# A change to a kernel

A Trainium2 kernel in raw Bass. Each change is traced through the code before it is run; then its result is given, and at the end why.

## The inputs

From the reference program:

~~~python
D_MODEL = 1024
BATCH = 1
SEQ = 1024
DEPTH = 1
DEC_BATCH = 8
DEC_SEQ = 4
PAST_LEN = 256
PAGE_SIZE = 128
SSM_WIDTH = D_MODEL // 2
SSM_GROUP_CH = 16
N_SSM_GROUPS = SSM_WIDTH // SSM_GROUP_CH
SSM_STATE = 64
HEAD_DIM = 64
HEADS_PER_GROUP = D_MODEL // 256
WINDOWS = (128, 512, 2048)
DILATIONS = (1, 4, 16)
N_ATTN_GROUPS = len(WINDOWS)
ATTN_QKV_WIDTH = N_ATTN_GROUPS * HEADS_PER_GROUP * HEAD_DIM
ATTN_OUT_WIDTH = HEADS_PER_GROUP * HEAD_DIM
IN_PROJ_WIDTH = SSM_WIDTH + 3 * ATTN_QKV_WIDTH
N_EXPERT_GROUPS = 4
EXPERTS_PER_GROUP = 8
N_EXPERTS = N_EXPERT_GROUPS * EXPERTS_PER_GROUP
TOP_K_IN_GROUP = 2
EXPERT_FF = D_MODEL // 4
RMS_EPS = 1e-6
NEG_INF = -1e30
kernel_name = "hybrid_s5_dilated_attn_hmoe_step"
~~~

The reference program's inputs, by name, type and shape:

~~~text
x_prompt: float32 [1, 1024, 1024]
x_sample: float32 [8, 4, 1024]
cache_k_w128: float32 [1, 8, 128, 4, 64]
cache_v_w128: float32 [1, 8, 128, 4, 64]
cache_k_w512: float32 [1, 8, 256, 4, 64]
cache_v_w512: float32 [1, 8, 256, 4, 64]
cache_k_w2048: float32 [1, 8, 256, 4, 64]
cache_v_w2048: float32 [1, 8, 256, 4, 64]
state_ssm_re: float32 [1, 8, 32, 64]
state_ssm_im: float32 [1, 8, 32, 64]
c_prompt: float32 [1, 1024]
c_sample: float32 [8, 1024]
w_ada: float32 [1, 1024, 6144]
b_ada: float32 [1, 6144]
g_norm_mix: float32 [1, 1024]
g_norm_ffn: float32 [1, 1024]
g_final: float32 [1024]
w_in: float32 [1, 1024, 2816]
ssm_a_re: float32 [1, 32, 64]
ssm_a_im: float32 [1, 32, 64]
ssm_b_re: float32 [1, 32, 64, 16]
ssm_b_im: float32 [1, 32, 64, 16]
ssm_c_re: float32 [1, 32, 16, 64]
ssm_c_im: float32 [1, 32, 16, 64]
ssm_log_step: float32 [1, 32]
ssm_d: float32 [1, 512]
w_glu: float32 [1, 512, 512]
w_br_ssm: float32 [1, 512, 1024]
w_br_attn: float32 [1, 256, 1024]
w_mgate: float32 [1, 1024, 2048]
b_mgate: float32 [1, 2048]
w_out: float32 [1, 1024, 1024]
w_router_grp: float32 [1, 1024, 4]
b_router_grp: float32 [1, 4]
w_router_exp: float32 [1, 1024, 32]
b_router_exp: float32 [1, 32]
w_exp_gate: float32 [1, 32, 1024, 256]
w_exp_up: float32 [1, 32, 1024, 256]
w_exp_down: float32 [1, 32, 256, 1024]
~~~

## The kernel

This version passes the check below. Parts that the changes do not touch are left out, as marked.

~~~python
import math
from contextlib import ExitStack
import numpy as np
import concourse.bass as bass
from concourse import mybir
ALU = mybir.AluOpType
ACT = mybir.ActivationFunctionType
AX = mybir.AxisListType
F32 = mybir.dt.float32
I32 = mybir.dt.int32
U32 = mybir.dt.uint32
P = 128
D = 1024
KT = D // P
SEQ = 1024
DEC_B, DEC_T = 8, 4
NS = DEC_B * DEC_T
N = SEQ + NS
TT = SEQ // P
NT = TT + 1
CH = 3
CW = N // CH
HEADS, HD = 4, 64
GROUPS = 3
DIL = (1, 4, 16)
WIN = (128, 512, 2048)
PAST = 256
SSM_W, SSM_G, SSM_C, SSM_S = 512, 32, 16, 64
SP2 = SSM_G // 2
L = 8
# ... lines 31 to 43 left out
NEG = -1e30
RING = 4
WB = 256
def rows_of(t):
    return P if t < TT else NS
class Counted:
    def __init__(self, sem):
        self.sem, self.n = sem, 0
    def step(self, eng, ins):
        self.n += 1
        ins.then_inc(self.sem, 1)
        eng.wait_ge(self.sem, self.n)
def build(nc, I, O, scratch):
    ctx = ExitStack()
    with ctx:
        def sb(name, shape, dt=F32, stack=ctx):
            return stack.enter_context(nc.sbuf_tensor(name, shape, dt))
        front_sems = []
        def sem(name):
            if front_sems is not None:
                s = nc.alloc_semaphore(name)
                front_sems.append(s)
                return s
            return ctx.enter_context(nc.semaphore(name))
        ident = sb("ident", [P, P])
        band_mask = sb("band_mask", [P, 2 * P])
        pair_mask = sb("pair_mask", [P, P])
        dec_mask = [sb(f"dec_mask{g}", [P, (128, 256, 64)[g] + NS]) for g in range(GROUPS)]
# ... lines 72 to 74 left out
        q_new = sb("q_new", [P, 6, NS])
        k_new = sb("k_new", [P, 6, NS])
        v_new = sb("v_new", [NS, 3 * WB])
        h_t = sb("h_t", [P, KT * N])
        ring = sb("ring", [P, RING, KT * WB])
        u_rows = sb("u_rows", [P, SSM_G, L, SSM_C])
        big = sb("big", [P, 19584])
        q_t = big[:, 0:6336].rearrange("p (c n) -> p c n", c=6)
        k_t = big[:, 6336:12672].rearrange("p (c n) -> p c n", c=6)
        v_rows = big[:, 12672:18816].rearrange("p (g t c) -> p g t c", g=GROUPS, t=TT)
        ht3 = h_t[:, :].rearrange("p (k n) -> p k n", k=KT)
        psum = ctx.enter_context(nc.psum_tensor("psum", [P, 8, 512], F32))
        bank = [psum[:, i, :] for i in range(8)]
# ... lines 88 to 96 left out
        in_blk = [("q", b) for b in range(3)] + [("k", b) for b in range(3)] + [("v", b) for b in range(3)]
        order = ada_blk[:8]
# ... lines 99 to 104 left out
        U_AT = [max(n for n in range(len(order)) if n % RING == 2 + w) for w in range(2)]
        SQ = WB // 4
        def samples_product(out, w, k):
            for x in range(4):
                m = nc.tensor.matmul(out[NS * x:NS * x + NS, 0:SQ], ht3[:, k, SEQ:N], w[:, k, SQ * x:SQ * (x + 1)],
                                     start=(k == 0), stop=(k == KT - 1))
            return m
        def block_src(kind, b):
            w, c = (w_ada, b * WB) if kind == "ada" else (w_in, IN_COL[kind] + b * WB)
            return w[:, c:c + WB].rearrange("(k p) c -> p k c", p=P)
        units = [("x", t, hf) for t in range(NT) for hf in range(2)]
        first_unit, last_unit = {}, {}
# ... lines 117 to 131 stand in the diff
        s_unit, s_ev = sem("unit_in_psum"), {"dve": sem("unit_copied_dve"), "act": sem("unit_copied_act")}
        s_ada, s_ac, s_adt, s_modv = (sem("ada_block_in_psum"), sem("ada_block_copied"), sem("ada_rows_turned"),
                                      sem("modulation_ready"))
        s_ct, s_cv = sem("cond_transposed"), sem("cond_copied")
        s_sig, s_silu, s_ssq, s_ms, s_sqrt, s_xn = (sem("cond_sigmoid"), sem("cond_silu"), sem("square_sums"),
                                                     sem("mean_square"), sem("root_ready"), sem("x_normed"))
        s_hmd, s_hma = sem("channels_modulated_dve"), sem("channels_modulated_act")
# ... lines 139 to 141 left out
        s_ksl = sem("k_rows_stored")
        s_vin, s_vready, s_vout = sem("vector_bias_loaded"), sem("vectors_ready"), sem("vectors_stored")
        with ExitStack() as st:
            part = sb("ada_parts", [1 + DEC_B, 4, WB], stack=st)
            wide = sb("ada_wide", [P, WB], stack=st)
# ... lines 147 to 151 left out
            ssq = sb("ssq", [P, NT], stack=st)
            rstd = sb("rstd", [P, NT], stack=st)
            iq = sb("iq", [P, 256], I32, stack=st)
            ip = sb("ip", [P, 4], I32, stack=st)
            fq = sb("fq", [P, 4, 256], stack=st)
# ... lines 157 to 168 stand in the diff
                return bank[6 if paired(b) and b % 2 else 7][:, 0:WB]
            with nc.Block() as block:
                @block.sync
                def _(sp):
                    sp.dma_start(c_rows[0:1, :], I["c_prompt"]).then_inc(s_small, 16)
# ... lines 174 to 179 left out
                        sp.dma_start(xr[:, 4 * i:4 * i + 4, :],
                                     I["x_prompt"][0, 4 * i * P:4 * (i + 1) * P].rearrange("(t p) d -> p t d", p=P)).then_inc(s_xrow[i], 16)
                    sp.dma_start(xr[0:NS, TT, :], I["x_sample"].rearrange("b t d -> (b t) d")).then_inc(s_xrow[1], 16)
                    for n, blk in enumerate(order):
                        if n >= RING:
# ... lines 185 to 190 stand in the diff
                            sp.dma_start(ring[:, n % RING, :], w_ada[n * P:(n + 1) * P, 0:2 * D]).then_inc(s_w[n % RING], 16)
                            continue
                        sp.dma_start(ring[:, n % RING, :].rearrange("p (k c) -> p k c", k=KT),
                                     block_src(*blk)).then_inc(s_w[n % RING], 16)
                    for w in range(2):
                        kind, b = order[U_AT[w]]
                        assert kind == "ada" and U_AT[w] % RING == 2 + w
                        sp.wait_ge(s_ada, b + 1)
                        sp.dma_start(ring[:, 2 + w, :].rearrange("p (k c) -> p k c", k=KT), block_src("u", w)).then_inc(s_w[2 + w], 16)
                @block.gpsimd
                def _(pool):
# ... lines 202 to 205 left out
                    nc.gpsimd.iota(iq[:, :], pattern=[[1, 256]], base=0, channel_multiplier=0).then_inc(s_iota, 1)
                    nc.gpsimd.iota(ip[:, 0:1], pattern=[[0, 1]], base=0, channel_multiplier=1).then_inc(s_iota, 1)
                    pool.wait_ge(s_adt, 1)
                    pool.wait_ge(s_ssq, 2)
                    pool.dma_start(vec, I["b_ada"][0:1, 2 * D:6 * D].to_broadcast([1 + DEC_B, 4 * D])).then_inc(s_vin, 16)
                    pool.dma_start(g_vec, I["g_norm_ffn"][0:1, :].to_broadcast([1 + DEC_B, D])).then_inc(s_vin, 16)
                    def store_vector(v):
                        pool.wait_ge(s_vready, v + 1)
                        cols = slice(v * D, (v + 1) * D)
                        pool.dma_start(scratch["vector_p"][:, cols], vec[0:1, cols]).then_inc(s_vout, 16)
# ... lines 216 to 236 stand in the diff
                    pe.wait_ge(s_id, 1)
                    pe.wait_ge(s_small, 96)
                    pe.wait_ge(s_silu, 1)
                    for k in range(KT):
                        nc.tensor.transpose(bank[0][:, 16 * k:16 * k + 9], c_rows[:, k * P:(k + 1) * P],
                                            ident[0:9, 0:9])
                    nc.tensor.transpose(bank[0][:, 256:336], p_rows[:, :], ident[0:80, 0:80]).then_inc(s_ct, 1)
                    pe.wait_ge(s_cv, 2)
                    def ada(n, b):
                        pe.wait_ge(s_w[n % RING], 16 * (n // RING + 1))
                        w = ring[:, n % RING, :].rearrange("p (k c) -> p k c", k=KT)
                        pe.wait_ge(s_ac, b - 1 if paired(b) and b > 8 else b)
                        for k in range(KT):
                            m = nc.tensor.matmul(ada_bank(b)[32 * (k % 4):32 * (k % 4) + 32, :], c_t[:, k, :], w[:, k, :],
                                                 start=(k < 4), stop=(k >= 4))
                        m.then_inc(s_ada, 1)
                    def ada_channels(k):
                        pe.wait_ge(s_w[k % RING], 16 * (k // RING + 1))
                        for x in range(4):
                            m = nc.tensor.matmul(bank[7][32 * x:32 * x + 32, :], c_t[:, k, :], ring[:, k % RING, 512 * x:512 * (x + 1)],
                                                 start=(k == 0), stop=(k == KT - 1))
                        m.then_inc(s_ada, 1)
                    def turn_ada():
                        pe.wait_ge(s_ac, KT)
                        for i in range(4):
# ... lines 262 to 268 stand in the diff
                            pe.wait_ge(s_xn, t + 1)
                            for hf in range(2):
                                e = 2 * t + hf
                                bank_free(e)
                                r = rows_of(t)
                                for k in range(4):
                                    m = nc.tensor.transpose(bank[e % NB][:, k * P:k * P + r],
                                                            xr[0:r, t, (4 * hf + k) * P:(4 * hf + k + 1) * P],
                                                            ident[0:r, 0:r])
                                m.then_inc(s_unit, 1)
# ... lines 279 to 289 left out
                    def channel_ready(k):
                        if k % 2 == 0:
                            pe.wait_ge(s_hmd, 2 + k // 2)
                        else:
                            pe.wait_ge(s_hma, 1 + k // 2)
                    def turn_k(m0):
# ... lines 296 to 303 stand in the diff
                        for c in range(2):
# ... lines 305 to 332 stand in the diff
                                bank_free(e)
                                for k in range(KT):
                                    if t == TT:
                                        m = samples_product(bank[e % NB], w, k)
                                        continue
                                    m = nc.tensor.matmul(bank[e % NB][:, 0:WB], token_cols(b, t, ht3[:, k, :]), w[:, k, :],
                                                         start=(k == 0), stop=(k == KT - 1))
                                m.then_inc(s_unit, 1)
                                e += 1
                def copy_unit(e, u, eng, nceng):
                    kind, a, b = u
                    src = bank[e % NB]
                    s = s_ev[owner[e]]
                    dve = owner[e] == "dve"
                    def copy(dst, view):
# ... lines 348 to 357 stand in the diff
                    else:
                        copy(v_rows[:, a, b, :], src[:, 0:WB]).then_inc(s, 1)
                @block.scalar
                def _(act):
# ... lines 362 to 365 left out
                    for part, tiles in enumerate((range(4), range(4, NT))):
# ... lines 367 to 373 left out
                        cols = slice(tiles[0], tiles[-1] + 1)
                        nc.scalar.activation(rstd[:, cols], ssq[:, cols], ACT.Sqrt).then_inc(s_sqrt, 1)
                    for e, u in enumerate(units):
                        if u[0] != "x" and units[e - 1][0] == "x":
                            act.wait_ge(s_modv, 2)
                            act.wait_ge(s_ev["dve"], evac_count(2 * NT - 2))
                            act.wait_ge(s_ev["act"], evac_count(2 * NT - 1))
# ... lines 381 to 386 stand in the diff
                        if u[0] == "x":
                            _, t, hf = u
                            r = rows_of(t)
                            nc.scalar.activation(ht3[:, 4 * hf:4 * hf + 4, t * P:t * P + r],
                                                 bank[e % NB].rearrange("p (k n) -> p k n", k=4)[:, :, 0:r], ACT.Copy).then_inc(s_ev["act"], 1)
# ... lines 392 to 394 left out
                def _(dve):
# ... lines 396 to 405 left out
                    def copy_ada(b):
                        dve.wait_ge(s_ada, b + 1)
                        V.tensor_copy(wide[:, :], ada_bank(b)).then_inc(s_ac, 1)
                        dve.wait_ge(s_ac, b + 1)
                        for x in range(4):
                            m = V.tensor_copy(part[:, x, :], wide[32 * x:32 * x + 1 + DEC_B, :])
                        c.step(dve, m)
                        if b == 8:
                            dve.wait_ge(s_vin, 32)
                        cols = slice((b - 8) * WB, (b - 7) * WB)
                        c.step(dve, V.tensor_tensor(part[:, 0:2, :], part[:, 0:2, :], part[:, 2:4, :], ALU.add))
                        c.step(dve, V.tensor_tensor(part[:, 0, :], part[:, 0, :], part[:, 1, :], ALU.add))
                        c.step(dve, V.tensor_tensor(vec[:, cols], vec[:, cols], part[:, 0, :], ALU.add))
                        if 16 <= b < 20:
                            c.step(dve, V.scalar_tensor_tensor(out=vec[:, cols], in0=vec[:, cols], scalar=1.0,
                                                               in1=g_vec[:, (b - 16) * WB:(b - 15) * WB], op0=ALU.add, op1=ALU.mult))
                        if b % 4 == 3:
                            dve.sem_inc(s_vready, 1)
# ... lines 424 to 432 left out
                    def copy_turned(units_):
                        for e in units_:
                            if owner[e] != "dve":
                                continue
                            _, t, hf = units[e]
                            r = rows_of(t)
# ... lines 439 to 448 stand in the diff
                    dve.wait_ge(s_adt, 1)
                    turned_ada = bank[6].rearrange("p (c x q) -> p x c q", c=4, x=4)
                    for x in range(2):
                        m = V.tensor_tensor(mod_t[:, 4 * x:4 * x + 4, :], turned_ada[:, x, :, 0:9],
                                            prm_t[:, 4 * x:4 * x + 4].unsqueeze(2).to_broadcast([P, 4, 9]), ALU.add)
                    m.then_inc(s_modv, 1)
# ... lines 455 to 461 left out
                    dve.sem_inc(s_modv, 1)
                    dve.wait_ge(s_ev["act"], evac_count(2 * NT - 1))
                    dve.wait_ge(s_ev["dve"], evac_count(2 * NT - 2))
                    h_s = ht3[:, :, SEQ:N].rearrange("p k (b t) -> p k b t", t=DEC_T)
                    per_seq = [P, KT, DEC_B, DEC_T]
                    c.step(dve, V.tensor_tensor(h_s, h_s, gain1[:, :, 1:9].unsqueeze(3).to_broadcast(per_seq), ALU.mult))
                    V.tensor_tensor(h_s, h_s, mod_t[:, 0:8, 1:9].unsqueeze(3).to_broadcast(per_seq), ALU.add).then_inc(s_hmd, 1)
# ... lines 469 to 523 stand in the diff
                            copy_k(job_at[e])
                        if u[0] == "x" or owner[e] != "dve":
# ... lines 526 to 538 stand in the diff
        kb_before = [sum(nkb[:u]) for u in range(len(att) + 1)]
        NU = len(att)
        def place(rows, g, t):
            if g == 0:
                return rows[t * P:(t + 1) * P]
            if g == 1:
                return rows[512 * (t // 4) + t % 4:512 * (t // 4 + 1):4]
            return rows[t:SEQ:8]
        c_rows4 = big[:, 18816:19328].rearrange("p (a c) -> p a c", a=4)
        h_rows4 = big[:, 19328:19584].rearrange("p (a c) -> p a c", a=2)
# ... lines 549 to 558 left out
        ATT_UNITS = NU - U_UNITS
        s_uu, s_uc = sem("u_unit_in_psum"), sem("u_unit_copied")
        def wait_pt_copied(eng, x):
            eng.wait_ge(s_pta if x % 2 == 0 else s_ptd, x // 2 + 1)
        with ExitStack() as st:
# ... lines 564 to 570 left out
            with nc.Block() as block:
                @block.gpsimd
                def _(pool):
# ... lines 574 to 580 left out
                    for g in range(GROUPS):
                        for t in range(TT):
                            dst = O[f"pv{g}"][0, 0].rearrange("s h d -> s (h d)")
# ... lines 584 to 586 left out
                            elif g == 1:
                                if t < 4:
                                    continue
                                dst = dst.rearrange("(i r) c -> r i c", r=4)[t % 4]
                            else:
                                dst = dst.rearrange("(i r) c -> r i c", r=8)[t]
                            pool.dma_start(dst, v_rows[:, g, t, :]).then_inc(s_vst, 16)
                            total += 1
                        dst = O[f"sv{g}"][0].rearrange("b t h d -> (b t) (h d)")
                        pool.dma_start(dst, v_new[:, g * WB:(g + 1) * WB]).then_inc(s_vst, 16)
# ... lines 597 to 600 left out
                def _(pe):
                    def scores(u):
# ... lines 603 to 605 left out
                        for h in range(HEADS):
                            par, k2 = h % 2, h // 2
                            lo = HD * par
# ... lines 609 to 629 left out
                    def u_unit(i):
                        b, t = i // NT, i % NT
                        pe.wait_ge(s_w[2 + b], 16 * (U_AT[b] // RING + 2))
# ... lines 633 to 679 left out
                def _(dve):
                    V = nc.vector
                    for i in range(NU + 1):
# ... lines 683 to 698 left out
                        if i < U_UNITS:
# ... lines 700 to 705 left out
                            else:
                                V.tensor_copy(u_rows[:, 16 * b:16 * b + 16, t, :],
                                              bank[7][:, 0:WB].rearrange("p (g c) -> p g c", c=SSM_C)).then_inc(s_uc, 1)
# ... lines 709 to 717 left out
                def _(act):
                    A = nc.scalar
                    for i in range(NU + 2):
# ... lines 721 to 731 left out
                        if 1 <= i <= NU:
                            for x in range(kb_before[i - 1], kb_before[i]):
                                if x % 2 == 0:
# ... lines 735 to 737 left out
                                    A.activation(pt_sb[:, (i - 1) % 2, x - kb_before[i - 1], :, :],
                                                 bank[4].rearrange("p (s c) -> p s c", s=HEADS), ACT.Copy).then_inc(s_pta, 1)
                        if i >= 2:
                            u = i - 2
                            act.wait_ge(s_pv, u + 1)
                            A.activation(o_sb[:, u % OB, :, 0:HD], bank[6][:, 0:WB].rearrange("p (h d) -> p h d", h=HEADS),
                                         ACT.Copy).then_inc(s_o, 1)
                        if U_UNITS <= i < NU:
# ... lines 746 to 752 left out
                            act.dma_start(scratch["gates"][u // 3, :, u % 3 * CW:(u % 3 + 1) * CW], g_att[:, u % GB, :]).then_inc(s_gst[u % GB], 16)
                            if u == ATT_UNITS - 1:
                                act.dma_start(ring[:, 0, :].rearrange("p (k c) -> p k c", k=KT),
                                              I["w_mgate"][0][:, 2 * WB:3 * WB].rearrange("(k p) c -> p k c", p=P)).then_inc(s_gw[0], 16)
                @block.sync
                def _(sp):
# ... lines 759 to 763 left out
                    for u, (g, t) in enumerate(att):
# ... lines 765 to 770 left out
                        dst = place(scratch["att_rows"].rearrange("n g h d -> n g (h d)")[:, g, :], g, t)
# ... lines 772 to 838 left out
        with ExitStack() as st:
# ... lines 840 to 847 left out
            s2 = sb("s2", [P, 288], stack=st)
# ... lines 849 to 866 left out
            with nc.Block() as block:
                @block.sync
                def _(sp):
                    def load_cache(src, dst, s, g):
                        rows = src[0].rearrange("n s h d -> n s (h d)")
# ... lines 872 to 930 left out
                def _(pe):
                    T_ = nc.tensor
                    done = [ATT_UNITS]
# ... lines 934 to 959 left out
                    for g in range(GROUPS):
# ... lines 961 to 975 left out
                        for nn in range(DEC_B):
                            for h in range(HEADS):
                                hp, lo = h // 2, 64 * (h % 2)
                                T_.matmul(bank[2][h * NS:(h + 1) * NS, 0:DK[g]], q_z[lo:lo + 64, hp, nn * NS:(nn + 1) * NS],
                                          kv[lo:lo + 64, nn, hp, :], start=(nn == 0), stop=(nn == DEC_B - 1))
                        for h in range(HEADS):
                            hp, lo = h // 2, 64 * (h % 2)
# ... lines 983 to 1017 left out
                def _(dve):
# ... lines 1019 to 1168 left out
                    lo, tm = tot[0], tot[1]
# ... lines 1170 to 1195 left out
                def _(act):
                    A = nc.scalar
                    done = [ATT_UNITS]
# ... lines 1199 to 1264 left out
        with ExitStack() as st:
# ... lines 1266 to 1278 left out
            with nc.Block() as block:
                @block.sync
                def _(sp):
# ... lines 1282 to 1287 left out
                    for t in range(DEC_T):
                        src = scratch["u_new"].rearrange("(b t) (g c) -> t b g c", t=DEC_T, c=SSM_C)[t]
# ... lines 1290 to 1323 left out
                def _(act):
# ... lines 1325 to 1354 left out
                    for n in range(SP2):
# ... lines 1356 to 1358 left out
                        src = bank[6 + n % 2]
                        src = src[:, 0:272].rearrange("p (i c) -> p i c", i=2)
# ... lines 1361 to 1383 left out
                def _(pe):
# ... lines 1385 to 1410 left out
                    for i in range(8):
                        r, lo = i % 2, 64 * (i % 2)
# ... lines 1413 to 1460 left out
                    for q in range(4):
# ... lines 1462 to 1468 left out
                        for j in range(4):
                            n = 4 * q + j
                            for r in range(2):
                                lo = 64 * r
# ... lines 1473 to 1673 left out
        cap, first, over = (limits[:, i, :] for i in range(3))
# ... lines 1675 to 1700 left out
        def take(*shape):
            n = int(np.prod(shape))
            v = R[:, at[0]:at[0] + n]
            at[0] += n
            if len(shape) == 2:
                v = v.rearrange("p (a b) -> p a b", a=shape[0])
            if len(shape) == 3:
                v = v.rearrange("p (a b c) -> p a b c", a=shape[0], b=shape[1])
            return v
# ... lines 1710 to 1716 left out
        both, earlier = take(NT, NE), take(NT, NE)
# ... lines 1718 to 2529 left out
def kernel(**inputs):
# ... lines 2531 to 2541 left out
    for name, shape in _SCRATCH:
        scratch[name] = nc.dram_tensor("tmp_" + name, shape, F32).ap()
# ... lines 2544 to 2546 left out
~~~

## The check

Each version is built for the chip and then run in the instruction-level simulator with its race detector on. The run must end, and the outputs must be finite and agree with the reference within bounds. A version can fail by a data race, a semaphore race, a deadlock, NaN or inf, wrong values, a read of memory that it has not written, or a refusal by the build. The simulator fills memory that was never written with NaN and refuses most reads of bytes that still belong to an earlier tile. The race detector takes semaphore waits and drains, with what follows from them, as order. Queue order serves between TensorE's matmuls and transposes, except in the row-tile case below; on another engine it does not order a compute instruction's write after an earlier compute instruction's read, whatever the distance. It also counts as data races, when nothing orders them, two engines on one PSUM bank and 32-partition quadrant, reads included; two matmuls from different row tiles of one tiling mode into one bank and quadrant; and two Pool instructions in which different Q7 cores both read or both write the same 16 partitions, the cores being counted from each operand's start partition. A wait on an engine's compute instruction covers its earlier compute instructions. Most reads of SBUF or PSUM bytes last written under another tensor's name are refused, padding included.

## Change 1, to the kernel above

~~~diff
--- before.py
+++ after.py
@@ -117,15 +117,27 @@
         for blk in order:
             first_unit[blk] = len(units)
             kind, b = blk
-            if kind in "qk":
-                units += [(kind, 2 * b + c, n) for c in range(2) for n in range(CH)]
-            elif kind == "v":
+            if kind == "v":
                 units += [(kind, b, t) for t in range(NT)]
             last_unit[blk] = len(units)
         NB = 6
         owner = ["dve" if (e % 2 == 0 or e < 8) else "act" for e in range(len(units))]
         def evac_count(e):
             return sum(1 for i in range(e + 1) if owner[i] == owner[e])
+        QK = in_blk[:6]
+        products = []
+        for g in range(len(QK)):
+            products += [(g, "P1"), (g, "rows")] + ([(g - 1, "P4"), (g - 1, "P3")] if g else []) + [(g, p) for p in ("P5", "P6", "P2", "P7")]
+        products += [(len(QK) - 1, "P4"), (len(QK) - 1, "P3")]
+        nth = {p: i + 1 for i, p in enumerate(products)}
+        HALF = SEQ // 2
+        u_mem = u_rows[:, :, :, :].rearrange("p g j c -> p (g j c)")
+        t_sum = [big[:, 12672 + 2048 * i:14720 + 2048 * i].rearrange("p (k n) -> p k n", k=4) for i in range(3)]
+        t_sum.append(u_mem[:, 0:2048].rearrange("p (k n) -> p k n", k=4))
+        w_sum = u_mem[:, 2048:4096].rearrange("p (i k c) -> p i k c", i=4, k=4)
+        q_srow = big[0:NS, 18816:19584]
+        s_pr, s_pa, s_pd = sem("product_in_psum"), sem("product_taken_act"), sem("product_taken_dve")
+        s_sp0, s_sd = sem("sums_ready_pool"), sem("sums_ready_dve")
         s_id, s_small, s_xrow = sem("identity_ready"), sem("small_loaded"), [sem(f"x_rows_loaded{i}") for i in range(2)]
         s_iota = sem("iota_ready")
         s_w = [sem(f"weights{i}_loaded") for i in range(RING)]
@@ -157,12 +169,32 @@
             fp = sb("fp", [P, 4], stack=st)
             tmpm = sb("tmpm", [P, 256], stack=st)
             krow = sb("krow", [P, 2, WB], stack=st)
+            k_srow = sb("k_sample_rows", [NS, 3 * WB], stack=st)
             xr = big[:, 19584 - NT * D:19584].rearrange("p (t d) -> p t d", t=NT)
             vec = ada_rows[0:1 + DEC_B, :]
             g_vec = sq[0:1 + DEC_B, :]
-            k_jobs = [(g, t) for g in range(GROUPS) for t in range(NT)
-                      if t == TT or t >= TT - min(WIN[g], SEQ) // P]
-            job_at = {last_unit[("k", 2)] + 3 + 3 * n // 2: n for n in range(len(k_jobs))}
+            k_jobs = [(g, t) for g in range(GROUPS) for t in range(TT - min(WIN[g], SEQ) // P, TT)]
+            FIRST_V = 2 * NT
+            job_at = {FIRST_V + 3 + 3 * n // 2: n for n in range(len(k_jobs))}
+            def w_block(g):
+                n = order.index(QK[g])
+                return ring[:, n % RING, :].rearrange("p (k c) -> p k c", k=KT)
+            def block_loaded(eng, g):
+                n = order.index(QK[g])
+                eng.wait_ge(s_w[n % RING], 16 * (n // RING + 1))
+            def sums_of(g):
+                w = w_block(g)
+                a11, a12, a21, a22 = (w[:, 4 * j:4 * j + 4, P * i:P * (i + 1)] for i in range(2) for j in range(2))
+                s1, s2, s3, s4 = (w_sum[:, i] for i in range(4))
+                return [(s1, a21, a22, ALU.add), (s2, s1, a11, ALU.subtract), (s3, a11, a21, ALU.subtract), (s4, a12, s2, ALU.subtract)]
+            def quarter(g, i, j):
+                dst = q_t if QK[g][0] == "q" else k_t
+                return dst[:, 2 * QK[g][1] + i, HALF * j:HALF * (j + 1)]
+            def sample_rows(g):
+                rows = q_srow if QK[g][0] == "q" else k_srow
+                return rows[:, WB * QK[g][1]:WB * (QK[g][1] + 1)]
+            def bank_of(g, x):
+                return bank[3 * (g % 2) + x]
             def paired(b):
                 return b < 20
             def ada_bank(b):
@@ -185,6 +217,8 @@
                             old = order[n - RING]
                             if old[0] == "ada":
                                 sp.wait_ge(s_ada, old[1] + 1)
+                            elif old in QK:
+                                sp.wait_ge(s_pr, nth[QK.index(old), "P3"])
                             else:
                                 sp.wait_ge(s_unit, last_unit[old])
                         if n < KT:
@@ -216,21 +250,29 @@
                         for t in range(DEC_T):
                             pool.dma_start(scratch["vector_s"][:, cols].rearrange("(b t) c -> t b c", t=DEC_T)[t],
                                            vec[1:1 + DEC_B, cols]).then_inc(s_vout, 16)
+                    block_loaded(pool, 0)
+                    done = 0
+                    for out, a, b_, op in sums_of(0):
+                        done += 1
+                        nc.gpsimd.tensor_tensor(out, a, b_, op).then_inc(s_sp0, 1)
+                        pool.wait_ge(s_sp0, done)
+                    pool.wait_ge(s_hmd, 1 + KT // 2)
+                    pool.wait_ge(s_hma, KT // 2)
+                    nc.gpsimd.tensor_tensor(t_sum[2], ht3[:, 4:8, HALF:SEQ], ht3[:, 0:4, HALF:SEQ], ALU.subtract).then_inc(s_sp0, 1)
                     for v in range(3):
                         store_vector(v)
+                    pool.wait_ge(s_pa, 3 * len(QK) - 1)
+                    for g in range(GROUPS):
+                        pool.dma_start(O[f"sk{g}"][0].rearrange("b t h d -> (b t) (h d)"), k_srow[:, g * WB:(g + 1) * WB]).then_inc(s_ksl, 16)
                     out_k = {0: "k0", 1: "k1", 2: "k2"}
                     for n, (g, t) in enumerate(k_jobs):
                         if n == 12:
                             store_vector(3)
                         pool.wait_ge(s_kt_ev, n + 1)
-                        if t < TT:
-                            lo = t - (TT - min(WIN[g], SEQ) // P)
-                            dst = O["p" + out_k[g]][0, 0].rearrange("s h d -> s (h d)")[lo * P:(lo + 1) * P, :]
-                            pool.dma_start(dst, krow[:, n % 2, :]).then_inc(s_ksl, 16)
-                        else:
-                            dst = O["s" + out_k[g]][0].rearrange("b t h d -> (b t) (h d)")
-                            pool.dma_start(dst, krow[0:NS, n % 2, :]).then_inc(s_ksl, 16)
-                        pool.wait_ge(s_ksl, 16 * (n + 1))
+                        lo = t - (TT - min(WIN[g], SEQ) // P)
+                        dst = O["p" + out_k[g]][0, 0].rearrange("s h d -> s (h d)")[lo * P:(lo + 1) * P, :]
+                        pool.dma_start(dst, krow[:, n % 2, :]).then_inc(s_ksl, 16)
+                        pool.wait_ge(s_ksl, 16 * (GROUPS + n + 1))
                     pool.wait_ge(s_vout, 16 * 4 * (1 + DEC_T))
                 @block.tensor
                 def _(pe):
@@ -262,7 +304,13 @@
                             m = nc.tensor.transpose(bank[6][:, i * P:(i + 1) * P], ada_rows[:, i * P:(i + 1) * P], ident[:, :])
                         m.then_inc(s_adt, 1)
                     def bank_free(e):
-                        if e >= NB:
+                        if FIRST_V <= e < FIRST_V + NB:
+                            g = len(QK) - 2 + (e - FIRST_V) // 3
+                            if e == FIRST_V:
+                                pe.wait_ge(s_modv, 4)
+                            pe.wait_ge(s_pa, 3 * g + 3)
+                            pe.wait_ge(s_pd, 5 * g + 5)
+                        elif e >= NB:
                             pe.wait_ge(s_ev[owner[e - NB]], evac_count(e - NB))
                     def turn_x(tiles):
                         for t in tiles:
@@ -296,8 +344,8 @@
                         g, t = k_jobs[m0]
                         if m0 == 0:
                             pe.wait_ge(s_ac, 20)
-                            for e0 in range(last_unit[("k", 2)] - 2, last_unit[("k", 2)]):
-                                pe.wait_ge(s_ev[owner[e0]], evac_count(e0))
+                            pe.wait_ge(s_pa, 3 * len(QK))
+                            pe.wait_ge(s_pd, 5 * len(QK))
                         else:
                             pe.wait_ge(s_kt_ev, m0)
                         r = rows_of(t)
@@ -305,28 +353,87 @@
                             m = nc.tensor.transpose(bank[6][0:r, c * P:(c + 1) * P],
                                                     k_t[:, 2 * g + c, t * P:t * P + r], ident[:, :])
                         m.then_inc(s_kt, 1)
-                    for n in range(8, len(order)):
+                    def product(g, name):
+                        w = w_block(g)
+                        a11, a12, a22 = w[:, 0:4, 0:P], w[:, 4:8, 0:P], w[:, 4:8, P:2 * P]
+                        lo, hi = slice(0, HALF), slice(HALF, SEQ)
+                        s1, s2, s3, s4 = (w_sum[:, i] for i in range(4))
+                        a, h, x, first, last = {
+                            "P1": (a11, ht3[:, 0:4, lo], 0, True, False),
+                            "P2": (a12, ht3[:, 4:8, lo], 0, False, True),
+                            "P3": (s4, ht3[:, 4:8, hi], 2, False, True),
+                            "P4": (a22, t_sum[3], 1, False, True),
+                            "P5": (s1, t_sum[0], 2, True, False),
+                            "P6": (s2, t_sum[1], 1, True, False),
+                            "P7": (s3, t_sum[2], 1, False, False)}[name]
+                        sums, done = (s_sd, 3 + 4 * (g - 1)) if g else (s_sp0, 0)
+                        if name == "P1":
+                            block_loaded(pe, g)
+                            if g >= 2:
+                                pe.wait_ge(s_pa, 3 * (g - 2) + 3)
+                        if name == "P2":
+                            pe.wait_ge(s_pa, 3 * g + 1)
+                        if name == "P3":
+                            pe.wait_ge(sums, done + 4)
+                            pe.wait_ge(s_pd, 5 * g + 3)
+                        if name == "P4":
+                            pe.wait_ge(s_sd, 3)
+                            pe.wait_ge(s_pd, 5 * g + 2)
+                        if name == "P5":
+                            pe.wait_ge(sums, done + 1)
+                            pe.wait_ge(s_sd, 1)
+                            if g >= 2:
+                                pe.wait_ge(s_pd, 5 * (g - 2) + 5)
+                        if name == "P6":
+                            pe.wait_ge(sums, done + 2)
+                            pe.wait_ge(s_sd, 2)
+                            if g >= 2:
+                                pe.wait_ge(s_pd, 5 * (g - 2) + 4)
+                        if name == "P7":
+                            pe.wait_ge(sums, done + 3)
+                            pe.wait_ge(s_sp0, 5)
+                            pe.wait_ge(s_pd, 5 * g + 1)
+                        for k in range(4):
+                            if g == 0 and name in ("P1", "P2"):
+                                channel_ready(k if name == "P1" else k + 4)
+                            m = nc.tensor.matmul(bank_of(g, x), a[:, k, :], h[:, k, :], start=(first and k == 0), stop=(last and k == 3),
+                                                 skip_group_check=True)
+                        m.then_inc(s_pr, 1)
+                    def sample_rows_of(g):
+                        if g == 0:
+                            for k in range(KT):
+                                channel_ready(k)
+                        else:
+                            pe.wait_ge(s_pa, 3 * (g - 1) + 2)
+                            pe.wait_ge(s_ac, 8 + 2 * g)
+                        for k in range(KT):
+                            m = samples_product(bank[7][:, WB:2 * WB], w_block(g), k)
+                        m.then_inc(s_pr, 1)
+                    def turn_sample_rows():
+                        pe.wait_ge(s_pa, 3 * len(QK) - 1)
+                        for c in range(12):
+                            rows = (q_srow if c < 6 else k_srow)[:, c % 6 * P:(c % 6 + 1) * P]
+                            m = nc.tensor.transpose(bank[0][:, NS * c:NS * (c + 1)], rows, ident[0:NS, 0:NS])
+                        m.then_inc(s_adt, 1)
+                    for g, name in products:
+                        if (g, name) == (len(QK) - 1, "P4"):
+                            turn_sample_rows()
+                        if name == "rows":
+                            sample_rows_of(g)
+                            continue
+                        product(g, name)
+                        if name == "P7":
+                            for n in range(order.index(QK[g]) + 1, order.index(QK[g]) + 3):
+                                pe.wait_ge(s_pa, 3 * g + 2)
+                                ada(n, order[n][1])
+                    for n in range(order.index(("v", 0)), len(order)):
                         kind, b = order[n]
                         if kind == "ada":
                             ada(n, b)
                             continue
                         pe.wait_ge(s_w[n % RING], 16 * (n // RING + 1))
                         w = ring[:, n % RING, :].rearrange("p (k c) -> p k c", k=KT)
-                        if kind in "qk":
-                            for c in range(2):
-                                for j in range(CH):
-                                    bank_free(e + j)
-                                for k in range(KT):
-                                    if e == 2 * NT:
-                                        channel_ready(k)
-                                    for j in range(CH):
-                                        m = nc.tensor.matmul(bank[(e + j) % NB][:, 0:CW], w[:, k, c * P:(c + 1) * P],
-                                                             ht3[:, k, j * CW:(j + 1) * CW],
-                                                             start=(k == 0), stop=(k == KT - 1))
-                                        if k == KT - 1:
-                                            m.then_inc(s_unit, 1)
-                                e += CH
-                        else:
+                        if kind == "v":
                             for t in range(NT):
                                 if e in job_at:
                                     turn_k(job_at[e])
@@ -348,10 +455,7 @@
                         if dve:
                             return nc.vector.tensor_copy(dst, view)
                         return nc.scalar.activation(dst, view, ACT.Copy)
-                    if kind in "qk":
-                        dst = q_t if kind == "q" else k_t
-                        copy(dst[:, a, b * CW:(b + 1) * CW], src[:, 0:CW]).then_inc(s, 1)
-                    elif b == TT:
+                    if b == TT:
                         for x in range(4):
                             m = copy(v_new[:, a * WB + SQ * x:a * WB + SQ * (x + 1)], src[NS * x:NS * x + NS, 0:SQ])
                         m.then_inc(s, 1)
@@ -381,6 +485,19 @@
                             for k in range(1, KT, 2):
                                 nc.scalar.activation(ht3[:, k, 0:SEQ], ht3[:, k, 0:SEQ], ACT.Identity,
                                                      bias=mod_t[:, k, 0:1], scale=gain1[:, k, 0:1]).then_inc(s_hma, 1)
+                            for g in range(len(QK)):
+                                act.wait_ge(s_pr, nth[g, "P1"])
+                                nc.scalar.activation(quarter(g, 1, 0), bank_of(g, 0), ACT.Copy).then_inc(s_pa, 1)
+                                act.wait_ge(s_pr, nth[g, "rows"])
+                                for x in range(4):
+                                    m = nc.scalar.activation(sample_rows(g)[:, SQ * x:SQ * (x + 1)], bank[7][NS * x:NS * x + NS, WB:WB + SQ], ACT.Copy)
+                                m.then_inc(s_pa, 1)
+                                act.wait_ge(s_pr, nth[g, "P2"])
+                                nc.scalar.activation(quarter(g, 0, 0), bank_of(g, 0), ACT.Copy).then_inc(s_pa, 1)
+                            act.wait_ge(s_adt, 2)
+                            for i, dst in enumerate((q_new, k_new)):
+                                nc.scalar.activation(dst[:, :, :], bank[0][:, 6 * NS * i:6 * NS * (i + 1)].rearrange("p (c n) -> p c n", c=6),
+                                                     ACT.Copy).then_inc(s_modv, 1)
                         if owner[e] != "act":
                             continue
                         act.wait_ge(s_unit, e + 1)
@@ -439,10 +556,52 @@
                             dve.wait_ge(s_unit, e + 1)
                             V.tensor_copy(ht3[:, 4 * hf:4 * hf + 4, t * P:t * P + r],
                                           bank[e % NB].rearrange("p (k n) -> p k n", k=4)[:, :, 0:r]).then_inc(s_ev["dve"], 1)
+                    J, J4, JN, J2 = (fq[:, k, :] for k in range(4))
+                    def additive(dst, w):
+                        c.step(dve, V.tensor_scalar(dst, tmpm[:, 0:w], -1.0, -NEG, ALU.add, ALU.mult))
+                    def build_masks():
+                        dve.wait_ge(s_iota, 2)
+                        c.step(dve, V.tensor_copy(fq[:, 0, :], iq[:, :]))
+                        c.step(dve, V.tensor_copy(fp[:, 0:1], ip[:, 0:1]))
+                        c.step(dve, V.tensor_scalar(ip[:, 1:2], ip[:, 0:1], 3, None, ALU.bitwise_and))
+                        c.step(dve, V.tensor_copy(fp[:, 1:2], ip[:, 1:2]))
+                        c.step(dve, V.tensor_scalar(ip[:, 2:3], ip[:, 0:1], 31, 2, ALU.bitwise_and, ALU.logical_shift_right))
+                        c.step(dve, V.tensor_copy(fp[:, 2:3], ip[:, 2:3]))
+                        c.step(dve, V.tensor_scalar(ip[:, 3:4], ip[:, 0:1], 1, None, ALU.bitwise_and))
+                        c.step(dve, V.tensor_copy(fp[:, 3:4], ip[:, 3:4]))
+                        for k, (a, b, o0, o1) in enumerate(((3, None, ALU.bitwise_and, None),
+                                                            (31, 2, ALU.bitwise_and, ALU.logical_shift_right),
+                                                            (1, None, ALU.bitwise_and, None))):
+                            if o1 is None:
+                                c.step(dve, V.tensor_scalar(tmpm[:, :].bitcast(I32), iq[:, :], a, None, o0))
+                            else:
+                                c.step(dve, V.tensor_scalar(tmpm[:, :].bitcast(I32), iq[:, :], a, b, o0, o1))
+                            c.step(dve, V.tensor_copy(fq[:, 1 + k, :], tmpm[:, :].bitcast(I32)))
+                        c.step(dve, V.tensor_scalar(tmpm[:, 0:P], J[:, 0:P], fp[:, 0:1], None, ALU.is_ge))
+                        additive(band_mask[:, 0:P], P)
+                        c.step(dve, V.tensor_scalar(tmpm[:, 0:P], J[:, 0:P], fp[:, 0:1], None, ALU.is_le))
+                        additive(band_mask[:, P:2 * P], P)
+                        c.step(dve, V.scalar_tensor_tensor(out=tmpm[:, 0:P], in0=J2[:, 0:P], scalar=fp[:, 3:4],
+                                                           in1=tmpm[:, 0:P], op0=ALU.is_equal, op1=ALU.mult))
+                        additive(pair_mask[:, :], P)
+                    def build_sample_masks():
+                        c.step(dve, V.tensor_scalar(tmpm[:, 0:P], J[:, 0:P], fp[:, 1:2], None, ALU.is_ge))
+                        additive(dec_mask[0][:, 0:128], 128)
+                        c.step(dve, V.tensor_scalar(tmpm[:, :], J4, fp[:, 1:2], None, ALU.is_equal))
+                        additive(dec_mask[1][:, 0:256], 256)
+                        additive(dec_mask[2][:, 0:64], 64)
+                        for g in range(GROUPS):
+                            op, w = (ALU.is_le if g == 0 else ALU.is_equal), (128, 256, 64)[g]
+                            c.step(dve, V.tensor_scalar(tmpm[:, 0:NS], J4[:, 0:NS], fp[:, 1:2], None, op))
+                            c.step(dve, V.scalar_tensor_tensor(out=tmpm[:, 0:NS], in0=JN[:, 0:NS], scalar=fp[:, 2:3],
+                                                               in1=tmpm[:, 0:NS], op0=ALU.is_equal, op1=ALU.mult))
+                            additive(dec_mask[g][:, w:w + NS], NS)
+                    build_masks()
                     normalise(0, range(4))
                     copy_turned(range(8))
                     normalise(1, range(4, NT))
                     copy_turned(range(8, 2 * NT))
+                    build_sample_masks()
                     dve.wait_ge(s_ada, KT)
                     V.tensor_copy(ada_rows[:, 0:512], bank[7]).then_inc(s_ac, KT)
                     dve.wait_ge(s_cv, 2)
@@ -469,55 +628,52 @@
                     for k in range(0, KT, 2):
                         V.tensor_scalar(ht3[:, k, 0:SEQ], ht3[:, k, 0:SEQ], gain1[:, k, 0:1], mod_t[:, k, 0:1],
                                         ALU.mult, ALU.add).then_inc(s_hmd, 1)
-                    def build_masks():
-                        dve.wait_ge(s_iota, 2)
-                        c.step(dve, V.tensor_copy(fq[:, 0, :], iq[:, :]))
-                        c.step(dve, V.tensor_copy(fp[:, 0:1], ip[:, 0:1]))
-                        c.step(dve, V.tensor_scalar(ip[:, 1:2], ip[:, 0:1], 3, None, ALU.bitwise_and))
-                        c.step(dve, V.tensor_copy(fp[:, 1:2], ip[:, 1:2]))
-                        c.step(dve, V.tensor_scalar(ip[:, 2:3], ip[:, 0:1], 31, 2, ALU.bitwise_and, ALU.logical_shift_right))
-                        c.step(dve, V.tensor_copy(fp[:, 2:3], ip[:, 2:3]))
-                        c.step(dve, V.tensor_scalar(ip[:, 3:4], ip[:, 0:1], 1, None, ALU.bitwise_and))
-                        c.step(dve, V.tensor_copy(fp[:, 3:4], ip[:, 3:4]))
-                        for k, (a, b, o0, o1) in enumerate(((3, None, ALU.bitwise_and, None),
-                                                            (31, 2, ALU.bitwise_and, ALU.logical_shift_right),
-                                                            (1, None, ALU.bitwise_and, None))):
-                            if o1 is None:
-                                c.step(dve, V.tensor_scalar(tmpm[:, :].bitcast(I32), iq[:, :], a, None, o0))
-                            else:
-                                c.step(dve, V.tensor_scalar(tmpm[:, :].bitcast(I32), iq[:, :], a, b, o0, o1))
-                            c.step(dve, V.tensor_copy(fq[:, 1 + k, :], tmpm[:, :].bitcast(I32)))
-                        J, J4, JN, J2 = (fq[:, k, :] for k in range(4))
-                        def additive(dst, w):
-                            c.step(dve, V.tensor_scalar(dst, tmpm[:, 0:w], -1.0, -NEG, ALU.add, ALU.mult))
-                        c.step(dve, V.tensor_scalar(tmpm[:, 0:P], J[:, 0:P], fp[:, 0:1], None, ALU.is_ge))
-                        additive(band_mask[:, 0:P], P)
-                        c.step(dve, V.tensor_scalar(tmpm[:, 0:P], J[:, 0:P], fp[:, 0:1], None, ALU.is_le))
-                        additive(band_mask[:, P:2 * P], P)
-                        c.step(dve, V.scalar_tensor_tensor(out=tmpm[:, 0:P], in0=J2[:, 0:P], scalar=fp[:, 3:4],
-                                                           in1=tmpm[:, 0:P], op0=ALU.is_equal, op1=ALU.mult))
-                        additive(pair_mask[:, :], P)
-                        c.step(dve, V.tensor_scalar(tmpm[:, 0:P], J[:, 0:P], fp[:, 1:2], None, ALU.is_ge))
-                        additive(dec_mask[0][:, 0:128], 128)
-                        c.step(dve, V.tensor_scalar(tmpm[:, :], J4, fp[:, 1:2], None, ALU.is_equal))
-                        additive(dec_mask[1][:, 0:256], 256)
-                        additive(dec_mask[2][:, 0:64], 64)
-                        for g in range(GROUPS):
-                            op, w = (ALU.is_le if g == 0 else ALU.is_equal), (128, 256, 64)[g]
-                            c.step(dve, V.tensor_scalar(tmpm[:, 0:NS], J4[:, 0:NS], fp[:, 1:2], None, op))
-                            c.step(dve, V.scalar_tensor_tensor(out=tmpm[:, 0:NS], in0=JN[:, 0:NS], scalar=fp[:, 2:3],
-                                                               in1=tmpm[:, 0:NS], op0=ALU.is_equal, op1=ALU.mult))
-                            additive(dec_mask[g][:, w:w + NS], NS)
+                    def take(out, other, where):
+                        taken[0] += 1
+                        V.tensor_tensor(out, other, where, ALU.add).then_inc(s_pd, 1)
+                        dve.wait_ge(s_pd, taken[0])
+                    taken = [0]
+                    summed = [3]
+                    def weight_sums(g, which):
+                        for i in which:
+                            out, a, b_, op = sums_of(g)[i]
+                            summed[0] += 1
+                            V.tensor_tensor(out, a, b_, op).then_inc(s_sd, 1)
+                            dve.wait_ge(s_sd, summed[0])
+                    dve.wait_ge(s_hmd, 1 + KT // 2)
+                    dve.wait_ge(s_hma, KT // 2)
+                    lo, hi = slice(0, HALF), slice(HALF, SEQ)
+                    V.tensor_tensor(t_sum[0], ht3[:, 0:4, hi], ht3[:, 0:4, lo], ALU.subtract).then_inc(s_sd, 1)
+                    dve.wait_ge(s_sd, 1)
+                    V.tensor_tensor(t_sum[1], ht3[:, 4:8, hi], t_sum[0], ALU.subtract).then_inc(s_sd, 1)
+                    dve.wait_ge(s_sd, 2)
+                    V.tensor_tensor(t_sum[3], ht3[:, 4:8, lo], t_sum[1], ALU.subtract).then_inc(s_sd, 1)
+                    for g in range(len(QK)):
+                        dve.wait_ge(s_pa, 3 * g + 1)
+                        dve.wait_ge(s_pr, nth[g, "P6"])
+                        take(quarter(g, 0, 1), quarter(g, 1, 0), bank_of(g, 1))
+                        dve.wait_ge(s_pr, nth[g, "P7"])
+                        take(quarter(g, 1, 1), quarter(g, 1, 0), bank_of(g, 1))
+                        take(quarter(g, 1, 1), quarter(g, 1, 1), bank_of(g, 2))
+                        if g + 1 < len(QK):
+                            block_loaded(dve, g + 1)
+                            weight_sums(g + 1, range(3))
+                        copy_ada(8 + 2 * g)
+                        copy_ada(9 + 2 * g)
+                        dve.wait_ge(s_pr, nth[g, "P4"])
+                        take(quarter(g, 1, 0), quarter(g, 1, 0), bank_of(g, 1))
+                        dve.wait_ge(s_pr, nth[g, "P3"])
+                        take(quarter(g, 0, 1), quarter(g, 0, 1), bank_of(g, 2))
+                        if g + 1 < len(QK):
+                            weight_sums(g + 1, range(3, 4))
                     def copy_k(n):
                         dve.wait_ge(s_kt, n + 1)
                         if n >= 2:
-                            dve.wait_ge(s_ksl, 16 * (n - 1))
+                            dve.wait_ge(s_ksl, 16 * (GROUPS + n - 1))
                         r = rows_of(k_jobs[n][1])
                         V.tensor_copy(krow[0:r, n % 2, :], bank[6][0:r, 0:WB]).then_inc(s_kt_ev, 1)
                     for e, u in enumerate(units):
-                        if u[0] != "x" and units[e - 1][0] == "x":
-                            build_masks()
-                        for b in range(8, 24):
+                        for b in range(20, 24):
                             if first_unit[("ada", b)] == e:
                                 copy_ada(b)
                         if e in job_at:
@@ -526,13 +682,11 @@
                             continue
                         dve.wait_ge(s_unit, e + 1)
                         copy_unit(e, u, dve, V)
-                    for b in range(8, 24):
+                    for b in range(20, 24):
                         if first_unit[("ada", b)] == len(units):
                             copy_ada(b)
                     for e0 in (len(units) - 1, len(units) - 2):
                         dve.wait_ge(s_ev[owner[e0]], evac_count(e0))
-                    V.tensor_copy(q_new[:, :, :], q_t[:, :, SEQ:N]).then_inc(s_modv, 1)
-                    V.tensor_copy(k_new[:, :, :], k_t[:, :, SEQ:N]).then_inc(s_modv, 1)
         att = [(g, t) for g in range(GROUPS) for t in range(TT)]
         has_prev = [(g == 0 and t >= 1) or (g == 1 and t >= 4) for g, t in att]
         nkb = [2 if h else 1 for h in has_prev]
~~~

### Trace

1. Hunks in diff order.
 - Units: q/k units vanish. `products` (six blocks of P1..P7 plus "rows"), `t_sum`, `w_sum`, `q_srow` and five semaphores appear.
 - Stage tensors: `k_srow` [32, 768] added; `k_jobs` loses the sample tile; helpers added.
 - Sync: a ring slot that held a q/k block is freed at P3.
 - Pool: `s_sp0` sums, `sk` stores from `k_srow`, `s_ksl` shifted by GROUPS.
 - PE: `bank_free`, `turn_k`, `product`, `sample_rows_of`, `turn_sample_rows`.
 - copy_unit: q/k branch removed.
 - ACT: `s_pa` copies, `q_new`/`k_new` from bank 0.
 - DVE: masks moved earlier, `t_sum` sums, `take`, `weight_sums`, adas 8..19 copied in the group loop; tail copies removed.

2. Algebra. `sums_of`: S1=a21+a22, S2=S1-a11, S3=a11-a21, S4=a12-S2. With b11, b21 the low half and b12, b22 the high half: T1=b12-b11, T2=b22-T1, T3=b22-b12, and `t_sum[3]`=b21-T2, the usual T4 negated. Bank x=0 holds P1, then P1+P2, which is C11. Bank x=1 holds P6, +P7, +P4; adding P1 at each stage gives U2, U3 and C21, the sign absorbed by the negated T4. Bank x=2 holds P5, then P5+P3. The takes give quarter(1,1)=U3+P5 and quarter(0,1)=U2+P5+P3, both correct. P1, P5 and P6 start their banks; P2, P3, P4 and P7 accumulate. The Trainium skill's PSUM page has `first_mm` clear bits only within one bank, so groups interleaved over three banks keep theirs.

3. Bank traffic, g=0. Does P2 write bank 0 while ACT reads P1? `pe.wait_ge(s_pa, 3 * g + 1)` closes it. P7 into bank 1 waits `s_pd` 1 (U2 taken). P4 waits `s_pd` 2, P3 waits 3. For g=2 on the same banks: P1 waits `s_pa` 3, P5 `s_pd` 5, P6 `s_pd` 4; take 4 is the last reader of bank 1. For g=5: `s_pa` 12, `s_pd` 20 and 19. Banks 0..5 held x units before; `channel_ready(0)` waits `s_hmd` 2, reached after DVE waited for every x copy.

4. Bank 7 carries rows and even adas. rows(1) waits `s_ac` 10, so adas 8 and 9 have been copied. ada 8 waits `s_pa` 2, so ACT has read rows(0). For g=5: rows waits `s_ac` 18, ada 18 waits `s_pa` 17. ACT and DVE reads alternate through PE. Bank 6 meets `turn_k` only after `s_ac` 20.

5. Sums and ring. Does DVE overwrite S1..S3 under PE? It waits for P7(g); PE issues P5, P6, P2, P7, and the PSUM page states that matmuls complete in program order. S4 is rewritten after P3(g). For g=0 Pool wrote the sums: P7(0) waits `s_sp0` 5, so Pool's reads precede DVE's first rewrite. Counts: T sums take `s_sd` to 3, S1..S4 of block 1 to 7; `done`=3 agrees, and block 5 ends at 23 with `done`=19. DVE waits after each weight sum, so S4's read of S2 ends before S2 is rewritten. Ring slot g is refilled after P3(g); P4(g), rows(g), the sums and the earlier products all come before P3(g) or are waited for by it.

6. Possible cycle: the next block needs a slot, P3 needs DVE, DVE needs the next block. Lines 99 to 104 are left out; the printed loops need q/k blocks at 8, 11, 14 and so on, each followed by two adas, and `U_AT` asserting adas at n%4 = 2 and 3 is consistent with this. Block 11 replaces ada 7, not a q/k block, so it loads before P3(0). DVE waits for it, copies adas 8 and 9, and rows(1) proceeds. P4(0) and P3(0) need `s_pd` 2 and 3, already reached. Load 12 then follows P3(0), and load 14 follows ada 9. The last trip has no g+1 sums. Nothing cycles.

7. Aliases. `t_sum[0..2]` lie on `v_rows` (12672 to 18816), and before that on `xr`. x reads are behind `s_ev`; v copies wait for `s_unit`, whose PE instructions follow all products. `w_sum` and `t_sum[3]` use `u_rows`, which is refilled in the next block. `q_srow` ends at 19584, inside `big`; ACT writes it after the x copies. All views keep their tensor's name.

8. Sample rows. ACT gathers four partition groups into `q_srow` or `k_srow`. `turn_sample_rows` waits `s_pa` 17, past the P2 copy of g=4 (15), so bank 0 is free. Twelve transposes fill 384 of 512 columns. ACT waits `s_adt` 2 and copies 192 columns each into `q_new` and `k_new`, bringing `s_modv` to 4. v unit 18, in bank 0, waits for 4. Chunk c is 128 channels, as in `q_t` before. The removed DVE tail was the only printed reader of q_t/k_t sample columns.

9. v units: 18 to 44, 18%6=0. Units 18..20 wait `s_pa` 15 and `s_pd` 25; 21..23 wait 18 and 30. From 24 on, `s_ev` counts owners of printed units. k jobs: 1+4+8=13, the last at unit 39. Pool's `store_vector(3)` at n=12 needs ada 23, copied at unit 36: no stall. `s_ksl`: three sample stores plus job 0 make 64, which Pool waits for in full before job 1; DVE's n=2 wait is also 64, so no partial count is accepted. The final wait, 256, covers all 16 stores.

10. Masks. Built before `normalise`, they still wait `s_iota` 2 and each step is waited on; `tmpm` and `fq` are their own tensors. The order of values is unchanged.

11. Legality. Pool's new operands are all SBUF, starting at partition 0, never PSUM. Each take has one PSUM input. Moving widths are 512 columns, one bank. `k_srow` adds 3072 bytes per partition; the total cannot be formed, because allocations at 72 to 74 and 147 to 151 are left out. `skip_group_check` is a builder keyword whose handling is not printed.

12. Weighing. The riskiest new access is DVE's rewrite of S1..S3 while PE still multiplies block g; `dve.wait_ge(s_pr, nth[g, "P7"])` closes it. No certain or possible fault was found in the printed lines. What remains is space, the unseen order list and fp32 rounding of the rearranged sums, which is small. The forecast is a pass.

Verdict before the run: it passes the check (chance of passing: 79 in 100).

### Result

The version passed the check. It also gave the right result on a Trainium2 chip.

## Why change 1 passed

A near version failed with a data race:

~~~text
PsumBankConflict: PSUM bank conflict (core 0): PE WRITE(psum) and the earlier Activation READ(psum) both use PSUM bank 7, partitions 0-31, and nothing orders them: the earlier instruction is Activation instruction #23 and engine PE is only synchronized with Activation instructions through #22.
Prior Instruction I-1439 : ACT Activation wait:S[product_in_psum]>=2 out=[dt.float32@big_set+18816:[[19584, 32], [1, 64]]] in=[dt.float32@psum_set+3840:[[4096, 32], [1, 64]], 0, 1, 0] func=ActivationFunctionType.Copy 
[cut]
~~~

From that version to this one:

~~~diff
--- before.py
+++ after.py
@@ -425,4 +425,5 @@
                         if name == "P7":
                             for n in range(order.index(QK[g]) + 1, order.index(QK[g]) + 3):
+                                pe.wait_ge(s_pa, 3 * g + 2)
                                 ada(n, order[n][1])
                     for n in range(order.index(("v", 0)), len(order)):
~~~

The easiest place to break is bank 7, which holds two things. `samples_product(bank[7][:, WB:2 * WB], w_block(g), k)` writes the sample rows, ACT drains them in four copies, and after P7 PE writes the even ada into columns 0 to 255 of the same bank and partitions. Disjoint columns do not help: the check counts a bank and 32-partition quadrant, reads included, and the Trainium skill's PSUM page says the same of the chip.

`pe.wait_ge(s_pa, 3 * g + 2)` orders the pair. At g=0 it asks for 2, the increment on the last of the four row copies; at g=5 it asks for 17.

The near version lacks only this line. Its message shows the ACT read at psum offset 3840 = 7·512 + 256, waiting for `product_in_psum` 2 and writing `big` at 18816, which is `q_srow`: the first row copy of g=0. PE was synchronized only through instruction #22, likely the P1 copy that P2 waits for with `s_pa` 1. The PE writer is not named in what is printed; it is likely `ada` 8. In `ada`, `s_ac` counts DVE copies and so says nothing of ACT's read.

The trace in hindsight. Step 4 decided it: "ada 8 waits `s_pa` 2, so ACT has read rows(0)" is exactly the line that the near version lacks. Step 12 ranked another access, the rewrite of S1..S3, as the riskiest.

Step 8 is false in "The removed DVE tail was the only printed reader of q_t/k_t sample columns": `turn_k` also read columns 1024 to 1055 of `k_t`, through the sample jobs that `k_jobs` had and this change drops. The conclusion stands.

Step 10 is false in "Built before `normalise`" for the sample masks: only `build_masks()` runs there, while `build_sample_masks()` runs after both `normalise` calls and `copy_turned(range(8, 2 * NT))`. This does no harm, since it follows `build_masks()` on the same engine and each step is waited on.

Steps 6 and 9 inferred the block order, which stands in left-out lines, including ada 23 at unit 36; step 11 left the space total and `skip_group_check` open. The pass settles that the build accepts the space and keyword, that nothing deadlocks, and that rounding stays within bounds.

To carry over. When a change puts a second kind of product into a PSUM bank that another engine drains, check that each later matmul into that bank and quadrant waits for that engine's own read, even at disjoint columns; a semaphore counting a different engine's copies does not cover it unless that engine has itself waited for the read.
